# A change to a kernel

A Trainium2 kernel in raw Bass. Each change is traced through the code before it is run; then its result is given, and at the end why.

## The inputs

From the reference program:

~~~python
D_MODEL = 1024
BATCH = 1
SEQ = 256
DEPTH = 2
HEAD_DIM = 64
N_HEADS_A = D_MODEL // (2 * HEAD_DIM)
N_HEADS_B = D_MODEL // (2 * HEAD_DIM)
N_HEADS_C = D_MODEL // (2 * HEAD_DIM)
A_WIDTH = N_HEADS_A * HEAD_DIM
B_WIDTH = N_HEADS_B * HEAD_DIM
HYB_IN = 3 * A_WIDTH + 3 * B_WIDTH + N_HEADS_B
DIFF_QK = 2 * N_HEADS_C * HEAD_DIM
DIFF_V = N_HEADS_C * 2 * HEAD_DIM
D_FF = 2816
CONV_WIDTH = 3
ROPE_THETA = 10000.0
DILATED_PATTERNS = ((128, 1), (512, 4), (2048, 16))
BLOCK_Q = 128
NORM_EPS = 1e-6
SUBLN_EPS = 1e-5
N_EVEN = (DEPTH + 1) // 2
N_ODD = DEPTH // 2
GRID_W = 64
CTX_LEN = 256
N_EVEN_2 = (DEPTH + 1) // 2
N_ODD_2 = DEPTH // 2
BLK = 128
A_HEADS = 4
A_DIM = 128
A_WIDTH_2 = A_HEADS * A_DIM
A_CHUNK = 64
B_HEADS = 8
B_KV = 2
B_WIN = 128
C_HEADS = 8
C_KV = 2
D_HEADS = 8
NA_ROWS = 8
NA_COLS = 16
MIX_WIDTH = A_WIDTH_2 + B_HEADS * HEAD_DIM
EPS = 1e-6
NEG = -1e30
EVEN_COLS = sum(EVEN_SPLITS)
ODD_COLS = sum(ODD_SPLITS)
f32 = jnp.float32
def setup_inputs(seed=0):
    out = dict(first_inputs(seed))
    for name, value in second_inputs(seed + 1).items():
        if name != "x":
            out[name + "_2"] = value
    return out
def setup_inputs(seed=0):
    import zlib
    import numpy as np
    out = dict(_drawn_inputs(seed))
    spreads = {}
    factors = {'final_norm': 2.917,
     'diff_subln': 4.789,
     'ffn_conv_b': 7.195,
     'norm_g_2': 8.0,
     'ffn_conv_b_2': 8.0,
     'mlstm_head_g_2': 22.856,
     'swa_qk_g_2': 8.0,
     'swa_sink_2': 8.0,
     'gqa_qk_g_2': 8.0,
     'na_qk_g_2': 8.0,
     'na_rpb_2': 21.46}
    for name, (base, spread) in spreads.items():
        noise = np.random.default_rng([zlib.crc32(name.encode()), seed]).standard_normal(out[name].shape)
        drawn = base * np.exp(spread * noise) if base else spread * noise
        out[name] = jnp.asarray(drawn.astype(out[name].dtype))
    for name, factor in factors.items():
        out[name] = (out[name] * factor).astype(out[name].dtype)
    return out
~~~

## The kernel

This version passes the check below. Parts that the changes do not touch are left out, as marked.

~~~python
import math
from contextlib import ExitStack
import numpy as np
import concourse.bass as bass
from concourse import mybir
ALU = mybir.AluOpType
ACT = mybir.ActivationFunctionType
F32 = mybir.dt.float32
F32R = mybir.dt.float32r
AX_X = mybir.AxisListType.X
P = 128
D = 1024
KT = D // P
DH = 64
NH = 8
FF = 2816
FC = FF // P
SEQ = 256
TT = 4
CTX, LAT, ALL = (0, 1), (2, 3), (0, 1, 2, 3)
# ... lines 21 to 24 left out
HIGHS = 4
# ... lines 26 to 28 left out
EPS, SUB_EPS = 1e-6, 1e-5
# ... lines 30 to 52 left out
    first = np.clip(col - 8, 0, 48)
# ... lines 54 to 73 left out
        self.name, self.eng, self.sem, self.noted, self.n = name, eng, sem, noted, 0
    def one(self, step=None):
        self.n += 1
        if step is not None:
            self.note(step)
        return 1
    def note(self, step):
        self.noted[step] = self.n
def program(nc, io, out, known, noted, debug=None):
    with ExitStack() as ctx:
        base = -(-nc.sbuf_base // 32) * 32
        used = [0]
        def sb(name, width, dtype=F32, over=None):
            at = used[0] if over is None else over
            if over is None:
                used[0] += -(-width // 8) * 8
            return nc.alloc_sbuf_tensor_at(name, [P, width], dtype, offset=base + 4 * at)
# ... lines 91 to 105 left out
        work = sb("work", 4608)
# ... lines 107 to 109 left out
        final_g = sb("final_g", D)
        head_g = sb("head_g", 512)
        sub_g = sb("sub_g", 8)
        qk_g = sb("qk_g", 3 * P)
# ... lines 114 to 120 stand in the diff
        acol = sb("acol", 2 * 2 * 16)
        gbias = sb("gbias", 4)
        fbias = sb("fbias", 1)
        stat = sb("stat", 64)
# ... lines 125 to 129 left out
        spread = sb("spread_rstd", 512)
        squared = sb("head_squares", 512)
        lam_in = work[:, 1024:1280]
        psum = [ctx.enter_context(nc.psum_tensor(f"bank{i}", [P, 512], F32)) for i in range(8)]
        def sem(name):
            return ctx.enter_context(nc.semaphore(name))
        tensor_done, vector_done, scalar_done, gpsimd_done = sem("tensor_done"), sem("vector_done"), sem("scalar_done"), sem("gpsimd_done")
# ... lines 137 to 146 left out
        SEM = {"T": tensor_done, "V": vector_done, "A": scalar_done, "G": gpsimd_done}
        def done(*step):
            return known.get(step, 0)
        def const(name, a=0, b=None, rows=slice(0, P)):
            o, w = AT[name]
            return con[rows, o + a:o + (w if b is None else b)]
        ident = const("ident")
        xt = x_t[:, :].rearrange("p (t d) -> p t d", t=TT)
        nTh = nt_high[:, :].rearrange("p (k t) -> p k t", k=KT)
        nTl = nt_low[:, :].rearrange("p (k t) -> p k t", k=KT)
# ... lines 157 to 159 left out
        def pick(n, row, rows=slice(0, P)):
            return const("ident", row, row + 1, rows).to_broadcast([n, P])
        stream, halves, first_half, first_slot = [], [], {}, {}
# ... lines 163 to 195 left out
        OUT_CUTS = cuts_of(1024)
# ... lines 197 to 202 left out
        def add_up(ph, w, ada=None):
# ... lines 204 to 216 left out
        def add_down_halves(ph, w, ada=()):
# ... lines 218 to 248 left out
        def take_half(T):
            m = Count.half
            Count.half += 1
            u, raw, high = halves[m]
            T.eng.wait_ge(gpsimd_done, done("G", "low", m))
            return high(whigh[:, m % HIGHS, :]), raw(wlow[:, u % SLOTS, :]), m
        def half_read(T, i, m):
            i.then_inc(tensor_done, T.one(("T", "half", m)))
            u = halves[m][0]
            if m + 1 == len(halves) or halves[m + 1][0] != u:
                T.note(("T", "slot", u))
        def ahead(A, upto):
            while Count.high < min(upto, len(halves)):
                m = Count.high
                Count.high += 1
                u, raw, high = halves[m]
                A.eng.wait_ge(slot_full[u % SLOTS], 16 * (u // SLOTS + 1))
                if m >= HIGHS:
                    A.eng.wait_ge(tensor_done, done("T", "half", m - HIGHS))
                A.eng.activation(high(whigh[:, m % HIGHS, :]), raw(wslot[:, u % SLOTS, :]), ACT.Copy).then_inc(scalar_done, A.one(("A", "high", m)))
# ... lines 269 to 274 left out
        def product(T, out_, left, right, first, last):
            (lh, ll), (rh, rl) = left, right
            T.eng.matmul(out_, lh, rh, start=first, stop=False)
            T.eng.matmul(out_, ll, rh, start=False, stop=False)
            return T.eng.matmul(out_, lh, rl, start=False, stop=last)
# ... lines 280 to 284 left out
        def squares_A(A, ph, parts):
            for step, bank, t, a, b in parts:
                A.eng.wait_ge(SEM[step[0]], done(*step))
                for c in range(a, b, 512):
                    A.eng.activation(psum[bank][:, 0:512], xt[:, t, c:c + 512], ACT.Square, scale=D ** -0.5,
                                     accum_out=stat[:, 2 * t + c // 512:2 * t + c // 512 + 1]).then_inc(scalar_done, A.one(("A", ph, "squares", step[3])))
                    A.eng.wait_ge(scalar_done, A.n)
        def rstd_V(V, ph, tiles):
            t0, n = tiles[0], len(tiles)
            s2 = stat[:, 2 * t0:2 * t0 + 2 * n].rearrange("p (t h) -> p t h", h=2)
            V.eng.wait_ge(vector_done, V.n)
            V.eng.scalar_tensor_tensor(out=stat[:, 16:16 + n], in0=s2[:, :, 0], scalar=EPS, in1=s2[:, :, 1], op0=ALU.add, op1=ALU.add).then_inc(vector_done, V.one())
            V.eng.wait_ge(vector_done, V.n)
            V.eng.reciprocal(stat[:, 16:16 + n], stat[:, 16:16 + n]).then_inc(vector_done, V.one(("V", ph, "inverse")))
            V.eng.wait_ge(scalar_done, done("A", ph, "rstd"))
        def rstd_A(A, ph, tiles):
            n = len(tiles)
            A.eng.wait_ge(vector_done, done("V", ph, "inverse"))
            A.eng.activation(stat[:, 24:24 + n], stat[:, 16:16 + n], ACT.Sqrt).then_inc(scalar_done, A.one(("A", ph, "rstd")))
        def norm_A(A, ph, tiles):
            rstd_A(A, ph, tiles)
            A.eng.wait_ge(scalar_done, A.n)
            for j in range(1, len(tiles), 2):
                A.eng.activation(XN[j], xt[:, tiles[j], :], ACT.Copy, scale=stat[:, 24 + j:25 + j]).then_inc(scalar_done, A.one(("A", ph, "xn", j)))
        def norm_V(V, ph, tiles):
            rstd_V(V, ph, tiles)
            for j in range(0, len(tiles), 2):
                V.eng.tensor_scalar(XN[j], xt[:, tiles[j], :], stat[:, 24 + j:25 + j], None, ALU.mult).then_inc(vector_done, V.one(("V", ph, "xn", j)))
        def norm_T(T, ph, tiles):
            for j in range(len(tiles)):
                e = "VA"[j % 2]
                T.eng.wait_ge(SEM[e], done(e, ph, "xn", j))
                for k in range(KT):
                    i = T.eng.transpose(psum[k][:, j * P:(j + 1) * P], XN[j][:, k * P:(k + 1) * P], ident)
                    if j == len(tiles) - 1:
                        i.then_inc(tensor_done, T.one(("T", ph, "k", k)))
        TMP = [gate[:, 1024:1536], gate[:, 1536:2048]]
        def span(tiles):
            return slice(tiles[0] * P, (tiles[-1] + 1) * P)
        def warm_T(T, bank, count):
            for _ in range(count):
                T.eng.matmul(psum[bank][:, 0:P], ident, ident, start=True, stop=True)
        SPREAD = 3
        turned_k = lambda k: psum[4 + k % 4][:, k // 4 * SEQ:k // 4 * SEQ + SEQ]
        def turn_x_T(T, ph, x_ph, half, free=()):
            for e, step in free:
                T.eng.wait_ge(SEM[e], done(*step))
            for j, t in enumerate(LAT):
                T.eng.wait_ge(vector_done, done("V", x_ph, "x", 2 * half + j))
                for k in range(4 * half, 4 * half + 4):
                    i = T.eng.transpose(turned_k(k)[:, j * P:(j + 1) * P], xt[:, t, k * P:(k + 1) * P], ident)
            i.then_inc(tensor_done, T.one(("T", ph, "turned", half)))
        def front_T(T, ph, x_ph):
            if x_ph != "setup":
                turn_x_T(T, ph, x_ph, 1)
            if x_ph not in ("setup", "1.0 ffn down", "1.1 ffn down"):
# ... lines 341 to 355 stand in the diff
            V.eng.tensor_copy(spread[:, 0:SEQ], psum[SPREAD][:, 0:SEQ]).then_inc(vector_done, V.one())
            V.eng.wait_ge(vector_done, V.n)
            for k in range(KT + 1):
                if k < KT:
                    a, b = which(k, 1)
                    V.eng.scalar_tensor_tensor(out=turned_k(k), in0=turned_k(k), scalar=a, in1=spread[:, 0:SEQ],
                                               op0=ALU.mult, op1=ALU.mult).then_inc(vector_done, V.one(("V", ph, "features", k)))
                if k >= 1:
# ... lines 364 to 366 left out
                    high = nTh[:, q, span(LAT)].bitcast(F32)
                    if b is None:
                        V.eng.tensor_tensor(nTl[:, q, span(LAT)], turned_k(q), high, ALU.subtract).then_inc(vector_done, V.one(("V", ph, "low", q)))
# ... lines 370 to 382 stand in the diff
                if b is None:
                    A.eng.activation(nTh[:, k, span(LAT)], turned_k(k), ACT.Copy).then_inc(scalar_done, A.one(("A", ph, "high", k)))
                else:
# ... lines 386 to 393 stand in the diff
                if k < KT:
                    V.eng.wait_ge(tensor_done, done("T", ph, "k", k))
                    for s in sorted({t // 2 for t in tiles}):
                        lo = [j for j, t in enumerate(tiles) if t // 2 == s][0] * P
                        dst, src = TMP[k % 2][:, lo:lo + SEQ], psum[k][:, lo:lo + SEQ]
# ... lines 399 to 401 left out
                            V.eng.tensor_scalar(dst, src, a, None, ALU.mult).then_inc(vector_done, V.one(("V", ph, "features", k)))
                        else:
                            V.eng.tensor_scalar(dst, src, a, b, ALU.mult, ALU.add).then_inc(vector_done, V.one(("V", ph, "features", k)))
# ... lines 405 to 410 left out
        def norm_evac_A(A, ph, tiles):
            for k in range(KT):
                A.eng.wait_ge(vector_done, done("V", ph, "features", k))
                A.eng.activation(nTh[:, k, span(tiles)], TMP[k % 2][:, 0:len(tiles) * P], ACT.Copy).then_inc(scalar_done, A.one(("A", ph, "high", k)))
        def pieces_of(cuts, tiles_of, reader):
            out_ = []
            for c, (a, b) in enumerate(cuts):
# ... lines 418 to 425 stand in the diff
                    half, q = h4 // 2, h4 % 2
                    for p in mine:
                        bank = p["n"] % banks
                        if h4 == 0 and p["n"] >= banks:
                            o = pieces[p["n"] - banks]
                            T.eng.wait_ge(SEM[o["reader"]], done(o["reader"], ph, "piece", o["n"]))
# ... lines 432 to 446 left out
                            i.then_inc(tensor_done, T.one(("T", ph, "piece", p["n"])))
# ... lines 448 to 457 left out
                    E.eng.wait_ge(tensor_done, done("T", ph, "piece", p["n"]))
# ... lines 459 to 462 left out
                        E.eng.tensor_copy(to, view(src)).then_inc(E.sem, E.one(("V", ph, "piece", p["n"])))
                    else:
                        E.eng.wait_ge(E.sem, E.n)
                        E.eng.activation(to, view(src), func).then_inc(E.sem, E.one(("A", ph, "piece", p["n"])))
# ... lines 467 to 472 left out
        def residual_V(V, ph, parts, gated, first=0, end=None):
            for n, (step, bank, t, a, b) in list(enumerate(parts))[first:end]:
                V.eng.wait_ge(tensor_done, done(*step))
                src = psum[bank][:, 0:b - a]
                if gated:
                    s = t // 2
                    V.eng.tensor_tensor(src, src, gate[:, s * D + a:s * D + b], ALU.mult).then_inc(vector_done, V.one())
                V.eng.wait_ge(vector_done, V.n)
                V.eng.tensor_tensor(xt[:, t, a:b], xt[:, t, a:b], src, ALU.add).then_inc(vector_done, V.one(("V", ph, "x", n)))
# ... lines 482 to 553 left out
            i.then_inc(tensor_done, T.one(("T", ph, "turn", g)))
        def turns_T(T, ph, groups, banks=tuple(range(8)), needs=()):
            for g in range(len(groups)):
                turn_T(T, ph, groups, g, banks, needs if g == 0 else ())
        def turns_evac(E, ph, groups, which, banks=tuple(range(8))):
# ... lines 559 to 562 left out
                E.eng.wait_ge(tensor_done, done("T", ph, "turn", g))
# ... lines 564 to 567 left out
                        E.eng.tensor_copy(dst, src).then_inc(E.sem, E.one(("V", ph, "turn", g)))
                    else:
                        E.eng.wait_ge(E.sem, E.n)
                        E.eng.tensor_scalar(dst, src, scale, None, ALU.mult).then_inc(E.sem, E.one(("V", ph, "turn", g)))
                else:
                    E.eng.wait_ge(E.sem, E.n)
                    E.eng.activation(dst, src, ACT.Copy, scale=scale).then_inc(E.sem, E.one(("A", ph, "turn", g)))
        NB, PROBS, TURN, OUT, CLOSE, LOW = 4, 2, 3, 4, 5, 7
# ... lines 576 to 589 left out
                    i.then_inc(tensor_done, T.one(("T", ph, "scores", s)))
# ... lines 591 to 597 left out
                    i.then_inc(tensor_done, T.one(("T", ph, "turn", q)))
# ... lines 599 to 612 left out
                    i.then_inc(tensor_done, T.one(("T", ph, "out", q)))
        def att_V(V, ph, jobs, aside={}):
# ... lines 615 to 620 left out
                    V.eng.wait_ge(tensor_done, done("T", ph, "scores", s))
                    mn = mxs[:, s % NB:s % NB + 1]
                    if s >= NB:
                        V.eng.wait_ge(tensor_done, done("T", ph, "turn", s - NB))
# ... lines 625 to 657 left out
        def att_A(A, ph, jobs, aside={}):
# ... lines 659 to 676 left out
                    A.eng.wait_ge(tensor_done, done("T", ph, "turn", q))
                    if q >= NB:
                        A.eng.wait_ge(tensor_done, done("T", ph, "out", q - NB))
# ... lines 680 to 684 left out
                    A.eng.wait_ge(tensor_done, done("T", ph, "out", q))
# ... lines 686 to 706 left out
        def in_T(T, ph, cuts, pieces, normed, between={}):
# ... lines 708 to 730 left out
                            i.then_inc(tensor_done, T.one(("T", ph, "piece", p["n"])))
# ... lines 732 to 746 left out
                            E.eng.wait_ge(tensor_done, done("T", ph, "piece", p["n"]))
# ... lines 748 to 758 left out
        def out_T(T, ph, tiles, banks, free, left, ready, gates=None, early=None):
# ... lines 760 to 782 left out
                                i.then_inc(tensor_done, T.one(("T", ph, "piece", n)))
                            yield
        def out_V(V, ph, tiles, banks, gated=False):
# ... lines 786 to 791 left out
                                V.eng.wait_ge(tensor_done, done("T", ph, "piece", n))
# ... lines 793 to 798 left out
                                V.eng.tensor_tensor(cols, cols, psum[banks[n]][:, :], ALU.add).then_inc(vector_done, V.one(("V", ph, "x", n)))
                            yield
        def out_A(A, ph, tiles, banks, gates=None):
# ... lines 802 to 818 left out
        SCORES, TURNED, SUMMED = (4, 5), 6, 7
# ... lines 820 to 842 left out
                i.then_inc(tensor_done, T.one(("T", ph, "turn", q, heads[-1])))
# ... lines 844 to 854 left out
                    i.then_inc(tensor_done, T.one(("T", ph, "side", s)))
# ... lines 856 to 872 left out
                                    i.then_inc(tensor_done, T.one(("T", ph, "scores", s, x)))
# ... lines 874 to 900 left out
                    i.then_inc(tensor_done, T.one(("T", ph, "out", q)))
                    T.note(("T", ph, "sum", j["group"]))
                yield
        def pair_V(V, ph, steps, way, aside={}):
# ... lines 905 to 909 left out
                        V.eng.wait_ge(tensor_done, done("T", ph, "turn", s - RT - 1, 1))
# ... lines 911 to 914 left out
                        V.eng.wait_ge(tensor_done, done("T", ph, "scores", s, x))
# ... lines 916 to 928 left out
                    V.eng.scalar_tensor_tensor(out=j["low"], in0=j["view"](psum[TURNED]), scalar=j["scale"], in1=j["high"].bitcast(F32),
                                               op0=ALU.mult, op1=ALU.subtract).then_inc(vector_done, V.one(("V", ph, "side", s)))
# ... lines 931 to 1113 left out
        def up_V_both(V, ph, n, tap):
            for f in range(FC):
                for u in range(2):
# ... lines 1117 to 1123 left out
                    V.eng.scalar_tensor_tensor(out=c[:, :, 0:SEQ - 1], in0=g[:, :, 1:], scalar=tap(u, 2, f),
                                                      in1=c[:, :, 0:SEQ - 1], op0=ALU.mult, op1=ALU.add).then_inc(vector_done, V.one())
# ... lines 1126 to 1129 left out
                V.eng.wait_ge(scalar_done, done("A", ph, "silu", f))
                V.eng.wait_ge(vector_done, V.n)
# ... lines 1132 to 1138 stand in the diff
            if up in WITH_ADA:
                T.eng.wait_ge(vector_done, done("V", up, "rows", 0))
            else:
                T.eng.wait_ge(vector_done, done("V", up, "low", FC - 3 if n > SEQ else FC - 2))
            tok = lambda j: slice(j * P, (j + 1) * P)
            k = len(tiles)
            for half in range(2):
                for f0 in range(0, FC, 2):
# ... lines 1147 to 1152 stand in the diff
                        early(T)
                    wh, wl, m = take_half(T)
                    for c in range(2):
                        f = f0 + c
                        if half == 0:
                            T.eng.wait_ge(vector_done, done("V", up, "low", f))
# ... lines 1159 to 1165 left out
        def ahead_and_squares(A, ph, parts, steps, count):
            A.eng.wait_ge(scalar_done, A.n)
            A.eng.activation(stat[:, 32:33], const("ident", 0, 1), ACT.Sqrt).then_inc(scalar_done, A.one())
            per = len(parts) * steps // count
# ... lines 1170 to 1175 stand in the diff
            g, k = tile // KT, tile % KT
            n = ADA_N * layer + tile
# ... lines 1178 to 1185 left out
        def ada_rows_V(V, ph, layer, groups):
            V.eng.wait_ge(adab_in, 16 * 8 * 2)
            for g in groups:
                V.eng.wait_ge(tensor_done, done("T", ph, "rows", g))
                for j in range(4):
                    r = slice(32 * j, 32 * j + 2 + 2 * layer)
                    m = mod[r, g * 512:(g + 1) * 512]
                    V.eng.wait_ge(vector_done, V.n)
                    V.eng.tensor_tensor(m, psum[4 + g][r, :], m, ALU.add).then_inc(vector_done, V.one())
                V.note(("V", ph, "rows", g))
# ... lines 1196 to 1209 left out
        def ada_cols_V(V, ph, layer):
# ... lines 1211 to 1217 left out
            for m, w in enumerate((1, 3)):
                g3 = veccol[:, 32 + layer * 16 + m * 8:32 + layer * 16 + m * 8 + 8].rearrange("p (k o) -> p k o", o=1).to_broadcast([P, KT, 2])
                V.eng.wait_ge(vector_done, V.n)
                V.eng.scalar_tensor_tensor(
# ... lines 1222 to 1227 stand in the diff
                for half in range(2):
                    g, j = idx // 2, (idx % 2) * 2 + half
                    r = slice(32 * j, 32 * j + 4)
# ... lines 1231 to 1233 left out
            i.then_inc(tensor_done, T.one(("T", ph, "gates")))
# ... lines 1235 to 1574 left out
        def lay(kind, layer, k):
            base = {"attn": 0, "ffn": 16}[kind] + layer * 8 + k
            return veccol[:, base:base + 1]
# ... lines 1578 to 1580 left out
        def tap2(layer):
            def c(u, j, f):
                o = (2 + 2 * layer) * 88 + 44 * j + 22 * u + f
                return convcol[:, o:o + 1]
            return c
# ... lines 1586 to 1592 stand in the diff
            T.eng.wait_ge(x_in, 16 * 2)
            for half in range(2):
                for j, t in enumerate(LAT):
                    for k in range(4 * half, 4 * half + 4):
                        i = T.eng.transpose(turned_k(k)[:, j * P:(j + 1) * P], xt[:, t, k * P:(k + 1) * P], ident)
            i.then_inc(tensor_done, T.one(("T", "1.0 norm", "turned")))
# ... lines 1599 to 1607 left out
        def first_A(A):
            A.eng.wait_ge(vector_done, done("V", "setup", "eps"))
            A.eng.activation(stat[:, 32:33], lam[:, 6:7], ACT.Sqrt).then_inc(scalar_done, A.one())
            A.eng.wait_ge(x_in, 16 * 2)
            for t in LAT:
                for half in range(2):
                    A.eng.wait_ge(scalar_done, A.n)
                    A.eng.activation(psum[2][:, :], xt[:, t, half * 512:half * 512 + 512], ACT.Square, scale=D ** -0.5,
# ... lines 1616 to 1622 stand in the diff
                m = T.eng.transpose(psum[4][:, (i - 4) * 88:(i - 3) * 88], crow[i], const("ident", 0, 88, slice(0, 88)))
            m.then_inc(tensor_done, T.one(("T", "setup", "cols")))
        def setup_V(V):
# ... lines 1626 to 1629 left out
            pr = work[:, 2048:2176].rearrange("p (a e) -> p a e", a=2)
            V.eng.tensor_tensor(pr, l4[:, :, 0, :], l4[:, :, 1, :], ALU.mult).then_inc(vector_done, V.one())
# ... lines 1632 to 1638 stand in the diff
            V.eng.wait_ge(scalar_done, done("A", "setup", "exps"))
            V.eng.tensor_tensor(lam[:, 5:6], lam[:, 3:4], lam[:, 2:3], ALU.subtract).then_inc(vector_done, V.one())
            V.eng.wait_ge(vector_done, V.n)
            V.eng.tensor_scalar(lam[:, 4:5], lam[:, 5:6], LAM_INIT, None, ALU.subtract).then_inc(vector_done, V.one())
        def setup_A(A):
            A.eng.wait_ge(vector_done, done("V", "setup", "cols"))
# ... lines 1645 to 1650 left out
            for t in CTX:
                for half in range(2):
                    A.eng.wait_ge(scalar_done, A.n)
                    A.eng.activation(qkt[:, 4096:4608], xt[:, t, half * 512:half * 512 + 512], ACT.Square, scale=D ** -0.5,
                                     accum_out=stat[:, 2 * t + half:2 * t + half + 1]).then_inc(scalar_done, A.one())
        def ada_bias_load(act):
            for layer in range(2):
                for j in range(4):
                    for s in range(2):
                        src = io["ada_b_2"][layer:layer + 1, :].rearrange("o (g j n) -> o g j n", g=3, j=4)[:, :, j, :]
# ... lines 1661 to 1673 stand in the diff
            def gates_then_out_T(T):
                if gated:
                    gates_T(T, ph, gate_idx, streams, layer)
                proj_T(T, ph, OUT_CUTS, pieces, 8, {}, gates=ph if gated else None)
            pieces = pieces_of(OUT_CUTS, lambda c: tiles, lambda c, j: "V")
            parts = [(("T", ph, "piece", p["n"]), p["n"], p["t"], p["a"], p["b"]) for p in pieces]
# ... lines 1680 to 1682 left out
        def down_parts(ph, tiles):
            k = len(tiles)
            return [(("T", ph, "out", half), DOWN_BANKS[ph][k * half + j], t, 512 * half, 512 * half + 512) for half in range(2) for j, t in enumerate(tiles)]
        def ffn_phases(ph, norm, tiles, layer, block, gate_idx, mixed=None, following=None):
            n = len(tiles) * P
            lo = 512 - n
            up, down = ph + " up", ph + " down"
            nm, _, which = norm
# ... lines 1691 to 1699 left out
            if block == 1:
                tap = tap1(layer)
                phase(up, lambda T: (norm_T_(T), up_T(T, up, lo, n, True, nm)),
# ... lines 1703 to 1712 stand in the diff
                  lambda A: (norm_A_(A), up_A(A, up, n, (lambda u, f: tap(u, 1, f), lambda u, f: tap(u, 3, f)), True)), no_fence=unfenced)
            streams = sorted({t // 2 for t in tiles})
            def gates_then_down_T(T):
                if len(streams) == 1:
                    T.eng.wait_ge(vector_done, done("V", up, "low", FC - 3))
# ... lines 1718 to 1865 left out
        woven("1.1", ("1.1 norm", LAT, lambda k, s: (lay("attn", 1, k), None)), QKV_CUTS, plain(2, S2), {c: rope_1(S2) for c in (0, 1, 3, 4)},
              steps_1, lambda k: ("V", "1.1", "side", SUB_AT[k // 2]),
              [(16, 0), (8, 18), (24, 36), (0, 6), (8, 39), (8, 0)],
              aside_V={15: [lambda V: subln_sum_V(V, 0)], 16: [lambda V: subln_inverse_V(V, 0)],
                       29: [lambda V: subln_sum_V(V, 1)], 30: [lambda V: subln_inverse_V(V, 1)]},
# ... lines 1871 to 1889 stand in the diff
                d = kdup(t).rearrange("p (g two e) -> p g two e", g=2, two=2)
                for m in range(2):
# ... lines 1892 to 1896 left out
        def gained_V(V):
            quarters = lambda a: a.rearrange("p (m s q) -> p m s q", m=2, s=2)
            for g in GAINED:
                for j in range(2):
                    V.eng.tensor_tensor(gained_cos(g, j), AXIAL[j][0], gain(g), ALU.mult).then_inc(vector_done, V.one())
                    for s in range(2):
                        V.eng.tensor_tensor(quarters(gained_sin(g, j))[:, :, s, :], quarters(AXIAL[j][1])[:, :, s, :], quarters(gain(g))[:, :, 1 - s, :],
                                            ALU.mult).then_inc(vector_done, V.one())
            V.eng.tensor_tensor(near_g[:, :], gain(4), gain(5), ALU.mult).then_inc(vector_done, V.one())
# ... lines 1906 to 2057 left out
        woven("2.1", ("2.1 norm", ALL, shift_scale(1, 0)), ODD_CUTS, plain(0, S4), {c: headed[c][0] for c in headed},
              odd_steps, lambda k: ("V", "2.1", "split", k // 2) if k < 6 else ("V", "2.1", "group", k),
              [(16, 0), (8, 5), (32, 39), (8, 12), (8, 0)],
              after_V={**{c: [lambda V, c=c: roots[c][1](V, "2.1 in")] for c in headed}, odd_last: [split_V]},
              after_A={**{c: [roots[c][0]] for c in headed}, odd_last: [split_A]},
# ... lines 2063 to 2066 left out
        rows = lambda a: a.rearrange("(r n) -> r n", n=P)
        loads = [
            (con[:, P:NCONST], io["const"][:, P:NCONST]),
            (vrows[16:32, :], rows(io["ffn_norm"].rearrange("a n -> (a n)"))),
# ... lines 2071 to 2076 stand in the diff
            (qk_g[:, 0:P], bcast(io["swa_qk_g_2"], P)),
            (qk_g[:, P:2 * P], bcast(io["gqa_qk_g_2"], P)),
# ... lines 2079 to 2174 left out
~~~

## The check

Each version is built for the chip and then run in the instruction-level simulator with its race detector on. The run must end, and the outputs must be finite and agree with the reference within bounds. A version can fail by a data race, a semaphore race, a deadlock, NaN or inf, wrong values, a read of memory that it has not written, or a refusal by the build. The simulator fills memory that was never written with NaN and refuses most reads of bytes that still belong to an earlier tile.

## Change 1, to the kernel above

~~~diff
--- before.py
+++ after.py
@@ -114,7 +114,7 @@
         sink = sb("sink", NH)
         nsink = sb("nsink", NH)
         lam = sb("lam", 8)
-        veccol = sb("veccol", 80)
+        veccol = sb("veccol", 88)
         convcol = sb("convcol", 6 * 88)
         mod = sb("mod", 3 * 512)
         modcol = sb("modcol", 2 * 64)
@@ -341,15 +341,24 @@
                 T.eng.wait_ge(scalar_done, done("A", x_ph, "squares", 1))
             idle_bank = 1 if x_ph == "setup" else 2 if x_ph.endswith("down") else 0
             warm_T(T, idle_bank, 2 if x_ph == "setup" else 5)
+            spread_T(T, ph)
+            warm_T(T, idle_bank, 8)
+        def spread_T(T, ph):
             T.eng.wait_ge(vector_done, done("V", ph, "inverse"))
             for j in range(2):
                 i = T.eng.matmul(psum[SPREAD][:, j * P:(j + 1) * P], stat[:, 24 + j:25 + j].to_broadcast([P, P]), ident, start=True, stop=True)
             i.then_inc(tensor_done, T.one(("T", ph, "rstd")))
-            warm_T(T, idle_bank, 8)
         def front_V(V, ph, x_ph, which):
             s2 = stat[:, 4:8].rearrange("p (t h) -> p t h", h=2)
-            V.eng.wait_ge(scalar_done, done("A", x_ph, "squares", 1))
-            V.eng.tensor_scalar(stat[:, 16:18], s2[:, :, 0], EPS, None, ALU.add).then_inc(vector_done, V.one(("V", ph, "first")))
+            if ph == "2.0 norm":
+                g2 = stat[:, 48:52].rearrange("p (t h) -> p t h", h=2)
+                V.eng.wait_ge(scalar_done, done("A", x_ph, "squares", 3))
+                V.eng.scalar_tensor_tensor(out=stat[:, 36:38], in0=s2[:, :, 0], scalar=EPS, in1=s2[:, :, 1], op0=ALU.add, op1=ALU.add).then_inc(vector_done, V.one())
+                V.eng.wait_ge(vector_done, V.n)
+                V.eng.scalar_tensor_tensor(out=stat[:, 16:18], in0=stat[:, 36:38], scalar=EPS, in1=g2[:, :, 0], op0=ALU.mult, op1=ALU.add).then_inc(vector_done, V.one(("V", ph, "first")))
+            else:
+                V.eng.wait_ge(scalar_done, done("A", x_ph, "squares", 1))
+                V.eng.tensor_scalar(stat[:, 16:18], s2[:, :, 0], EPS, None, ALU.add).then_inc(vector_done, V.one(("V", ph, "first")))
             V.eng.wait_ge(scalar_done, done("A", ph, "root"))
             V.eng.reciprocal(stat[:, 24:26], stat[:, 24:26]).then_inc(vector_done, V.one(("V", ph, "inverse")))
             V.eng.wait_ge(tensor_done, done("T", ph, "rstd"))
@@ -370,13 +379,23 @@
                     else:
                         V.eng.scalar_tensor_tensor(out=nTl[:, q, span(LAT)], in0=turned_k(q), scalar=b, in1=high,
                                                    op0=ALU.add, op1=ALU.subtract).then_inc(vector_done, V.one(("V", ph, "low", q)))
+        def final_tokens_V(V, ph):
+            V.eng.wait_ge(scalar_done, done("A", ph, "final root"))
+            V.eng.reciprocal(stat[:, 40:42], stat[:, 40:42]).then_inc(vector_done, V.one())
+            V.eng.wait_ge(vector_done, V.n)
+            for j, t in enumerate(LAT):
+                V.eng.tensor_scalar(xt[:, t, :], work[:, j * D:(j + 1) * D], stat[:, 40 + j:41 + j], None, ALU.mult).then_inc(vector_done, V.one(("V", ph, "final tokens")))
         def front_A(A, ph, x_ph, which, next_ph):
             A.eng.wait_ge(vector_done, done("V", ph, "first"))
-            A.eng.wait_ge(scalar_done, done("A", x_ph, "squares", 3))
+            A.eng.wait_ge(scalar_done, done("A", x_ph, "gained" if ph == "2.0 norm" else "squares", 3))
             for j, t in enumerate(LAT):
-                A.eng.activation(stat[:, 24 + j:25 + j], stat[:, 2 * t + 1:2 * t + 2], ACT.Sqrt, bias=stat[:, 16 + j:17 + j]).then_inc(scalar_done, A.one(("A", ph, "root")))
+                last = stat[:, 49 + 2 * j:50 + 2 * j] if ph == "2.0 norm" else stat[:, 2 * t + 1:2 * t + 2]
+                A.eng.activation(stat[:, 24 + j:25 + j], last, ACT.Sqrt, bias=stat[:, 16 + j:17 + j]).then_inc(scalar_done, A.one(("A", ph, "root")))
             if x_ph == "setup":
                 ahead(A, first_half[next_ph] + 1)
+            if ph == "2.0 norm":
+                A.eng.activation(stat[:, 40:42], stat[:, 36:38], ACT.Sqrt).then_inc(scalar_done, A.one(("A", ph, "final root")))
+                ahead(A, first_half[next_ph] + HIGHS - 1)
             for k in range(KT):
                 a, b = which(k, 1)
                 A.eng.wait_ge(vector_done, done("V", ph, "features", k))
@@ -386,8 +405,44 @@
                     A.eng.activation(nTh[:, k, span(LAT)], turned_k(k), ACT.Identity, bias=b).then_inc(scalar_done, A.one(("A", ph, "high", k)))
                 if x_ph == "setup" and k in (1, 3, 5):
                     ahead(A, first_half[next_ph] + 2 + k // 2)
-                if x_ph != "setup" and k % 4 == 3:
+                if ph == "2.0 norm" and k == 1:
+                    ahead(A, first_half[next_ph] + HIGHS)
+                if x_ph != "setup" and ph != "2.0 norm" and k % 4 == 3:
                     ahead(A, first_half[next_ph] + HIGHS - 1 + k // 4)
+        context_k = lambda k: psum[(2, 3, 5, 6)[k % 4]][:, k // 4 * SEQ:k // 4 * SEQ + SEQ]
+        context_diag = lambda j: spread[:, SEQ + j * P:SEQ + (j + 1) * P]
+        def context_stats_V(V):
+            s2 = stat[:, 0:4].rearrange("p (t h) -> p t h", h=2)
+            V.eng.scalar_tensor_tensor(out=stat[:, 36:38], in0=s2[:, :, 0], scalar=EPS, in1=s2[:, :, 1], op0=ALU.add, op1=ALU.add).then_inc(vector_done, V.one())
+            V.eng.wait_ge(vector_done, V.n)
+            V.eng.reciprocal(stat[:, 36:38], stat[:, 36:38]).then_inc(vector_done, V.one(("V", "context", "inverse")))
+        def context_root_A(A):
+            A.eng.wait_ge(vector_done, done("V", "context", "inverse"))
+            A.eng.activation(stat[:, 40:42], stat[:, 36:38], ACT.Sqrt).then_inc(scalar_done, A.one(("A", "context", "root")))
+        def context_diag_V(V):
+            V.eng.wait_ge(scalar_done, done("A", "context", "root"))
+            for j in range(2):
+                V.eng.tensor_scalar(context_diag(j), ident, stat[:, 40 + j:41 + j], None, ALU.mult).then_inc(vector_done, V.one())
+            V.note(("V", "context", "diag"))
+        def context_turn_T(T):
+            T.eng.wait_ge(vector_done, done("V", "context", "diag"))
+            for k in range(KT):
+                for j in range(2):
+                    i = T.eng.matmul(context_k(k)[:, j * P:(j + 1) * P], xt[:, j, k * P:(k + 1) * P], context_diag(j), start=True, stop=True)
+            i.then_inc(tensor_done, T.one(("T", "context", "turned")))
+        def context_V(V, which):
+            V.eng.wait_ge(tensor_done, done("T", "context", "turned"))
+            for k in range(KT + 1):
+                if k < KT:
+                    a, b = which(k, 0)
+                    V.eng.tensor_scalar(context_k(k), context_k(k), a, b, ALU.mult, ALU.add).then_inc(vector_done, V.one(("V", "context", "features", k)))
+                if k >= 1:
+                    q = k - 1
+                    V.eng.wait_ge(scalar_done, done("A", "context", "high", q))
+                    V.eng.tensor_tensor(nTl[:, q, span(CTX)], context_k(q), nTh[:, q, span(CTX)].bitcast(F32), ALU.subtract).then_inc(vector_done, V.one(("V", "context", "low", q)))
+        def context_A(A, k):
+            A.eng.wait_ge(vector_done, done("V", "context", "features", k))
+            A.eng.activation(nTh[:, k, span(CTX)], context_k(k), ACT.Copy).then_inc(scalar_done, A.one(("A", "context", "high", k)))
         def norm_evac_V(V, ph, tiles, which):
             n = len(tiles) * P
             for k in range(KT + 1):
@@ -418,8 +473,38 @@
                 for j, t in enumerate(tiles_of(c)):
                     out_.append(dict(n=len(out_), c=c, j=j, t=t, a=a, b=b, reader=reader(c, j)))
             return out_
-        def proj_T(T, ph, cuts, pieces, banks, between, normed=None, gates=None):
-            for c, (a, b) in enumerate(cuts):
+        def first_cut_T(T, ph, normed, x_ph, cuts, pieces):
+            a, b = cuts[0]
+            taken, done_ = [], {}
+            T.eng.wait_ge(vector_done, done("V", "context", "low", KT - 1))
+            for tiles in (CTX, LAT):
+                for h4 in range(4):
+                    if tiles is CTX:
+                        taken.append(take_half(T))
+                    wh, wl, m = taken[h4]
+                    for p in pieces:
+                        if p["c"] != 0 or p["t"] not in tiles:
+                            continue
+                        if h4 == 0 and tiles is LAT:
+                            T.eng.wait_ge(vector_done, done("V", normed, "features", 0))
+                        for kk in range(2):
+                            k = 2 * h4 + kk
+                            if tiles is LAT:
+                                T.eng.wait_ge(vector_done, done("V", normed, "low", k))
+                            tok = slice(p["t"] * P, (p["t"] + 1) * P)
+                            i = product(T, psum[p["n"]][:, 0:b - a], (nTh[:, k, tok], nTl[:, k, tok]), (wh[:, kk, :], wl[:, kk, :]), k == 0, k == KT - 1)
+                        if p["j"] == 3:
+                            half_read(T, i, m)
+                            if h4 == 3:
+                                T.note(("T", ph, "piece", p["n"]))
+                        elif h4 == 3:
+                            i.then_inc(tensor_done, T.one(("T", ph, "piece", p["n"])))
+                    if tiles is CTX and h4 == 0:
+                        turn_x_T(T, normed, x_ph, 1)
+                    if tiles is CTX and h4 == 1:
+                        spread_T(T, normed)
+        def proj_T(T, ph, cuts, pieces, banks, between, normed=None, gates=None, first=0):
+            for c, (a, b) in list(enumerate(cuts))[first:]:
                 mine = [p for p in pieces if p["c"] == c]
                 for h4 in range(4):
                     wh, wl, m = take_half(T)
@@ -1132,7 +1217,7 @@
                 V.eng.tensor_tensor(up_hidden(ph, f, n), cbuf(f, 1, n), up_bank(ph, f, 0, n), ALU.mult).then_inc(vector_done, V.one(("V", ph, "product", f)))
             V.eng.wait_ge(vector_done, V.n)
             up_low_V(V, ph, FC - 1, n)
-        DOWN_BANKS = {"1.0 ffn down": (7, 4, 0, 1), "1.1 ffn down": (7, 4, 0, 1), "2.0 ffn down": (4, 5, 6, 7, 0, 1, 2, 3), "2.1 ffn down": (0, 1, 6, 7)}
+        DOWN_BANKS = {"1.0 ffn down": (7, 4, 0, 1), "1.1 ffn down": (7, 4, 2, 3), "2.0 ffn down": (4, 5, 6, 7, 0, 1, 2, 3), "2.1 ffn down": (0, 1, 6, 7)}
         def down_T(T, ph, up, tiles, middle=None, early=None):
             n = len(tiles) * P
             banks = DOWN_BANKS[ph]
@@ -1147,6 +1232,10 @@
                     if k == 4 and half == 0 and f0 == 4:
                         T.eng.wait_ge(vector_done, done("V", up, "low", FC - 1))
                         gates_T(T, ph, 5, [0, 1], 0, 0)
+                    if ph == "1.1 ffn down" and half == 0 and f0 == 6:
+                        context_turn_T(T)
+                    if ph == "1.1 ffn down" and half == 1 and f0 == 0:
+                        T.eng.wait_ge(vector_done, done("V", "context", "low", KT - 1))
                     if half == 1 and f0 == 8 and middle is not None:
                         middle(T)
                     if half == 1 and f0 == FC - 4 and early is not None:
@@ -1170,6 +1259,27 @@
             for c in range(count // steps):
                 ahead(A, first_half[ph] + steps * (c + 1) + HIGHS - (2 if c + 1 == count // steps else 0))
                 squares_A(A, ph, [(("V", ph, "x", n), bank, t, a, b) for n, (_, bank, t, a, b) in enumerate(parts)][c * per:(c + 1) * per])
+        gained = lambda j, c: work[:, j * D + 512 * c:j * D + 512 * c + 512]
+        def gained_tokens_V(V, ph, c):
+            V.eng.wait_ge(vector_done, V.n)
+            for j, t in enumerate(LAT):
+                V.eng.tensor_tensor(gained(j, c), xt[:, t, 512 * c:512 * c + 512], final_g[:, 512 * c:512 * c + 512], ALU.mult).then_inc(vector_done, V.one(("V", ph, "gained", 2 * c + j)))
+        def last_down_A(A, ph, parts):
+            A.eng.wait_ge(scalar_done, A.n)
+            A.eng.activation(stat[:, 32:33], const("ident", 0, 1), ACT.Sqrt).then_inc(scalar_done, A.one())
+            context_root_A(A)
+            for c in range(2):
+                for m in range(FC // 2):
+                    ahead(A, first_half[ph] + FC // 2 * c + m + 1 + HIGHS - (2 if c == 1 and m >= FC // 2 - 2 else 0))
+                    if c == 0 and 3 <= m < 7:
+                        context_A(A, 2 * m - 6)
+                        context_A(A, 2 * m - 5)
+                squares_A(A, ph, [(("V", ph, "x", n), bank, t, a, b) for n, (_, bank, t, a, b) in enumerate(parts)][2 * c:2 * c + 2])
+                for j in range(2):
+                    A.eng.wait_ge(vector_done, done("V", ph, "gained", 2 * c + j))
+                    A.eng.wait_ge(scalar_done, A.n)
+                    A.eng.activation(psum[parts[2 * c + j][1]][:, :], gained(j, c), ACT.Square, scale=D ** -0.5,
+                                     accum_out=stat[:, 48 + 2 * j + c:49 + 2 * j + c]).then_inc(scalar_done, A.one(("A", ph, "gained", 2 * c + j)))
         silu_c = st2[:, 64:80].rearrange("p (k s) -> p k s", s=2)
         silu_below = st2[:, 80:112].rearrange("p (k s) -> p k s", s=4)
         def ada_tile_T(T, ph, tile, layer):
@@ -1222,6 +1332,10 @@
                     out=acol[:, layer * 32 + m * 16:layer * 32 + (m + 1) * 16].rearrange("p (k s) -> p k s", s=2),
                     in0=modcol[:, layer * 64 + w * 16:layer * 64 + (w + 1) * 16].rearrange("p (k s) -> p k s", s=2),
                     scalar=1.0, in1=g3, op0=ALU.add, op1=ALU.mult).then_inc(vector_done, V.one())
+            if layer == 0:
+                tokens_a = acol[:, 0:16].rearrange("p (k s) -> p k s", s=2)[:, :, 1]
+                V.eng.wait_ge(vector_done, V.n)
+                V.eng.tensor_tensor(tokens_a, tokens_a, veccol[:, 80:88], ALU.mult).then_inc(vector_done, V.one())
         def gates_T(T, ph, idx, streams, layer, bank=4):
             n = 0
             for s in streams:
@@ -1586,7 +1700,7 @@
         phases = []
         def phase(name, T=None, V=None, A=None, no_fence=""):
             phases.append((name, {"T": T, "V": V, "A": A}, no_fence))
-        vrows, crow = work[0:80, 0:P], [work[0:88, P * (1 + i):P * (2 + i)] for i in range(6)]
+        vrows, crow = work[0:88, 0:P], [work[0:88, P * (1 + i):P * (2 + i)] for i in range(6)]
         def first_T(T):
             T.eng.wait_ge(ident_in, 16)
             warm_T(T, 1, 5)
@@ -1616,7 +1730,7 @@
                                      accum_out=stat[:, 2 * t + half:2 * t + half + 1]).then_inc(scalar_done, A.one(("A", "setup", "squares", 2 * half + t - 2)))
         def setup_T(T):
             T.eng.wait_ge(loaded, 16 * N_LOADS)
-            T.eng.transpose(psum[5][:, 0:80], vrows, const("ident", 0, 80, slice(0, 80)))
+            T.eng.transpose(psum[5][:, 0:88], vrows, const("ident", 0, 88, slice(0, 88)))
             for i in range(4):
                 T.eng.transpose(psum[6][:, i * 88:(i + 1) * 88], crow[i], const("ident", 0, 88, slice(0, 88)))
             for i in range(4, 6):
@@ -1632,7 +1746,7 @@
             V.eng.wait_ge(vector_done, V.n)
             V.eng.tensor_reduce(lam[:, 0:2], pr, AX_X, ALU.add).then_inc(vector_done, V.one(("V", "setup", "dots")))
             V.eng.wait_ge(tensor_done, done("T", "setup", "cols"))
-            V.eng.tensor_copy(veccol[:, 16:80], psum[5][:, 16:80]).then_inc(vector_done, V.one(("V", "setup", "vec")))
+            V.eng.tensor_copy(veccol[:, 16:88], psum[5][:, 16:88]).then_inc(vector_done, V.one(("V", "setup", "vec")))
             V.eng.tensor_copy(convcol[:, 0:352], psum[6][:, 0:352]).then_inc(vector_done, V.one())
             V.eng.tensor_copy(convcol[:, 352:528], psum[4][:, 0:176]).then_inc(vector_done, V.one(("V", "setup", "cols")))
         def setup_lambda_V(V):
@@ -1661,13 +1775,17 @@
                         dst = mod[32 * j + 2 * layer + s:32 * j + 2 * layer + s + 1, :]
                         act.dma_start(dst.rearrange("p (g n) -> p g n", g=3), src).then_inc(adab_in, 16)
         phase("setup", first_T, first_V, first_A)
+        def shift_scale(layer, m):
+            a, b = layer * 32 + m * 16, layer * 64 + 2 * m * 16
+            return lambda k, s: (acol[:, a + 2 * k + s:a + 2 * k + s + 1], modcol[:, b + 2 * k + s:b + 2 * k + s + 1])
         def proj_phase(ph, norm, cuts, tiles_of, dst, reader=lambda c, j: "VA"[j % 2], between={}, after_V={}, after_A={}):
             pieces = pieces_of(cuts, tiles_of, reader)
             banks = 7 if len(tiles_of(len(cuts) - 1)) == 4 else 6
             nm, tiles, which = norm
-            phase(ph, lambda T: (norm_T(T, nm, tiles), proj_T(T, ph, cuts, pieces, banks, between, nm)),
-                  lambda V: (norm_V(V, nm, tiles), norm_evac_V(V, nm, tiles, which), proj_read(V, ph, cuts, pieces, banks, dst, after_V)),
-                  lambda A: (norm_A(A, nm, tiles), norm_evac_A(A, nm, tiles), proj_read(A, ph, cuts, pieces, banks, dst, after_A)))
+            x_ph = "1.1 ffn down"
+            phase(ph, lambda T: (first_cut_T(T, ph, nm, x_ph, cuts, pieces), proj_T(T, ph, cuts, pieces, banks, between, nm, first=1)),
+                  lambda V: (front_V(V, nm, x_ph, which), final_tokens_V(V, nm), proj_read(V, ph, cuts, pieces, banks, dst, after_V)),
+                  lambda A: (front_A(A, nm, x_ph, which, ph), proj_read(A, ph, cuts, pieces, banks, dst, after_A)), no_fence="TVA")
         def out_phase(ph, tiles, gate_idx, layer=0):
             streams = sorted({t // 2 for t in tiles})
             gated = gate_idx is not None
@@ -1703,10 +1821,19 @@
                       lambda V: (norm_V_(V), up_V_causal(V, up, n, tap)),
                       lambda A: (norm_A_(A), up_A(A, up, n, (lambda u, f: tap(2, f), lambda u, f: tap(3, f)), False)), no_fence=unfenced)
                 early = None if following is None else lambda T: turn_x_T(T, following, down, 0, [("V", ("V", down, "cols"))])
-                phase(down, lambda T: down_T(T, down, up, tiles, lambda T: (T.eng.wait_ge(scalar_done, done("A", down, "squares", 1)), ada_cols_T(T, down, layer)), early),
-                      lambda V: (ada_rows_V(V, up, layer, (2,)), residual_V(V, down, down_parts(down, tiles), False, 0, 2), ada_cols_V(V, down, layer),
-                                 gained_V(V) if layer == 1 else None, residual_V(V, down, down_parts(down, tiles), False, 2)),
-                      lambda A: ahead_and_squares(A, down, down_parts(down, tiles), FC // 2, FC), no_fence="T")
+                down_T_ = lambda T: down_T(T, down, up, tiles, lambda T: (T.eng.wait_ge(scalar_done, done("A", down, "squares", 1)), ada_cols_T(T, down, layer)), early)
+                parts = down_parts(down, tiles)
+                if layer == 0:
+                    phase(down, down_T_,
+                          lambda V: (ada_rows_V(V, up, layer, (2,)), residual_V(V, down, parts, False, 0, 2), ada_cols_V(V, down, layer),
+                                     residual_V(V, down, parts, False, 2)),
+                          lambda A: ahead_and_squares(A, down, parts, FC // 2, FC), no_fence="T")
+                else:
+                    phase(down, down_T_,
+                          lambda V: (context_stats_V(V), ada_rows_V(V, up, layer, (2,)), context_diag_V(V), context_V(V, shift_scale(0, 0)),
+                                     residual_V(V, down, parts, False, 0, 2), gained_tokens_V(V, down, 0), ada_cols_V(V, down, layer),
+                                     gained_V(V), residual_V(V, down, parts, False, 2), gained_tokens_V(V, down, 1)),
+                          lambda A: last_down_A(A, down, parts), no_fence="T")
                 return
             tap = tap2(layer)
             phase(up, lambda T: (norm_T_(T), up_T(T, up, lo, n, False, nm)), lambda V: (norm_V_(V), up_V_both(V, up, n, tap)),
@@ -1871,19 +1998,7 @@
               aside_A={15: [lambda A: subln_root_A(A, 0)], 16: [lambda A: subln_scale_A(A, 0)],
                        29: [lambda A: subln_root_A(A, 1)], 30: [lambda A: subln_scale_A(A, 1)]},
               mixed="1.0 ffn down", following="1.1 norm2")
-        ffn_phases("1.1 ffn", ("1.1 norm2", LAT, lambda k, s: (lay("ffn", 1, k), None)), LAT, 1, 1, None, "1.1 out")
-        def final_A(A):
-            rstd_A(A, "final", LAT)
-            squares_A(A, "final", [(("V", "final", "x", j), j, t, 0, D) for j, t in enumerate(LAT)])
-        def final_V(V):
-            rstd_V(V, "final", LAT)
-            for j, t in enumerate(LAT):
-                V.eng.scalar_tensor_tensor(out=xt[:, t, :], in0=xt[:, t, :], scalar=stat[:, 24 + j:25 + j], in1=final_g[:, :],
-                                                  op0=ALU.mult, op1=ALU.mult).then_inc(vector_done, V.one(("V", "final", "x", j)))
-        phase("1 final", None, final_V, final_A)
-        def shift_scale(layer, m):
-            a, b = layer * 32 + m * 16, layer * 64 + 2 * m * 16
-            return lambda k, s: (acol[:, a + 2 * k + s:a + 2 * k + s + 1], modcol[:, b + 2 * k + s:b + 2 * k + s + 1])
+        ffn_phases("1.1 ffn", ("1.1 norm2", LAT, lambda k, s: (lay("ffn", 1, k), None)), LAT, 1, 1, None, "1.1 out", "2.0 norm")
         def dup_V(V, parts):
             V.eng.wait_ge(vector_done, V.n)
             for t, k in parts:
@@ -2071,6 +2186,7 @@
             (vrows[32:64, :], rows(io["norm_g_2"].rearrange("a b n -> (a b n)"))),
             (vrows[64:72, :], rows(io["c_ctx_2"])),
             (vrows[72:80, :], rows(io["c_2"][0])),
+            (vrows[80:88, :], rows(io["final_norm"])),
             (final_g[:, :], bcast(io["final_norm"], D)),
             (head_g[:, :], bcast(io["mlstm_head_g_2"], 512)),
             (sub_g[:, 0:1], io["diff_subln"].rearrange("o n -> n o")),
~~~

### Trace

1. The hunks, in order.
 - `veccol` grows from 80 to 88 columns.
 - `spread_T` is split out of `front_T`. `front_V` gains a "2.0 norm" branch using `stat[36:38]` and `stat[48:52]`.
 - `final_tokens_V` is new. `front_A` gains a branch with a "final root" into `stat[40:42]`.
 - The `context_*` helpers use PSUM banks 2, 3, 5, 6, `spread[256:512]`, and the CTX columns of `nTh`/`nTl`.
 - `first_cut_T` is new, and `proj_T` gets `first`.
 - `DOWN_BANKS["1.1 ffn down"]` becomes (7,4,2,3). `down_T` gets a context turn and a wait.
 - `gained_tokens_V` and `last_down_A` use `work[0:2048]`.
 - `tokens_a` is multiplied by `veccol[80:88]`. `vrows` becomes 88 rows, with a matching transpose, copy and load.
 - `proj_phase` is rewritten with `no_fence="TVA"`. The "1 final" phase is removed.

2. Setup. The load fills rows 80:88 of `vrows`, T waits `loaded, 16 * N_LOADS`, transposes 88 rows into `psum[5][:, 0:88]`, and V copies columns 16:88. `crow` starts at column 128, so there is no overlap with `vrows`. Growth is 32 bytes per partition. `veccol[80:88]` therefore holds the final gain as columns before it is used.

3. Algebra. With S the mean square of x, G that of x·g and r = 1/sqrt(S+EPS), normalising y = x·g·r gives x·g / sqrt(G + EPS/r²), so the addend is EPS·(S+EPS). The code forms `stat[36:38]` = S0+EPS+S1, then `stat[16:18]` = that·EPS + g0, and A takes the square root with g1 as input and that sum as bias. Index 48+2j+c matches g2[:, j, c]. The gain g enters once, through `tokens_a` with s=1, the stream that `which(k, 1)` reads. Final tokens are `work`·(1/sqrt(S+EPS)), with `work` = x·g. The values agree.

4. Context path. `matmul(context_k, xt[:, j, k...], context_diag(j))` yields features by tokens, scaled per token. `a, b = which(k, 0)` uses s=0, which `tokens_a` leaves alone. `stat[0:4]` is written by `setup_A`. A's "high" and V's "low" split the result. Each low waits "high" q, which itself follows "features" q, so the same-engine read after write is covered.

5. Does the 1.1 down phase deadlock? V computes stats, A the root, V the diag; T at half 0, f0=6 (half index 3) waits for the diag. A's m=3 call is `ahead(first+8)`, so index 7 waits for half 3, which T takes after the context turn. The turn needs only V's diag, which needs A's root, issued before the loop. Context high 6 and 7 come at m=6, after index 10, which waits half 6. T waits for context low 7 only after half index 10, whose high exists by then. The chain runs forward.

6. Do the context banks clash? `ada_rows_V` for group 2 reads bank 6 before `context_diag_V`, and T waits for the diag. The half 0 sums use 7 and 4. Half 1 starts banks 2 and 3 after context low 7, whose earlier V and A accesses are finished. These places are ordered.

7. Can A's new scratch writes into banks 7 and 4 meet T? After squares 0 and 1, A writes gained 0 into bank 7 and gained 1 into bank 4. `turn_x_T` for half 0 writes banks 4 to 7 at half 1, f0=18 (half index 20). Its explicit waits are "cols" and x 0, 1. By then T has taken halves 15 to 19. After c=0, A's `ahead` reached first+15, indices 0 to 14; index 15 is issued after gained 1. The Trainium skill's PSUM page states that the ScalarE queue is strict FIFO, and T reaches high 15 through the gpsimd "low" count, provided the low depends on that high, as its subtraction from raw requires. So the early turn is ordered.

8. The middle call is different: at f0=8 it runs before half 15 is taken and waits only for squares 1, then runs `ada_cols_T`. If that writes bank 7 or 4, nothing printed orders it against gained 0 and 1, and the PSUM page makes same-bank overlap an error. The wait on squares 1 hints at such a bank, but the early turn into banks 4 and 7 also needs that wait. The body of `ada_cols_T` is left out, so this stays open and is not a finding.

9. Half 1 ends in banks 2 and 3; A's squares and gained 2, 3 write there. In the next phase CTX pieces n=0, 1 go to banks 0 and 1, which are no longer down banks. `spread_T` writes bank 3 after V's "inverse", which follows A's "root", which waits gained 3. LAT pieces n=2, 3 go to banks 2 and 3 after "features" 0, which follows V's copy of bank 3 to `spread`. All are ordered. Pieces 4 to 6 reuse banks 4 to 6 after T has waited for low 7, the last read of the turned features.

10. Does `first_cut_T` starve on weights? It holds four halves before any release, and `HIGHS` is 4. `last_down_A` at m=8, c=1 has already reached first+24, two halves into the next phase. `front_A` adds index 2 before the features and index 3 at k=1. T needs index 3 only after `spread_T`, which it issues at h4=1, and features 0 and 1 depend on that spread and on the turn at h4=0. No cycle forms. `half_read` fires at j==3 in LAT only, in order 0 to 3, and the j=3 piece is noted on the same increment.

11. `final_tokens_V` overwrites `xt` LAT. T's half-1 turn precedes "rstd", which `front_V` waited for, and A's squares were waited for too. The removed final phase takes its `rstd` and square steps with it; their replacements are those of step 3. `gained_tokens_V` writes `work[0:2048]` during down and `final_tokens_V` reads it after. Whether the hidden buffer or the 2.0 projection destination lies in that range is on lines left out.

12. `stat` reuse. `stat[36:38]` and `stat[40:42]` serve the context first. V waited for the context root before its diag, and A's "final root" waits "first", which V issues after the diag. The new reuse is ordered.

13. No printed line yields a failure. The riskiest new access is A's gained write into banks 7 and 4; against the early turn it closes through highs 15 to 19 that T has already consumed, and against `ada_cols_T` it depends on an unseen bank. A pass is forecast, with a data race as the main alternative.

Verdict before the run: it passes the check (chance of passing: 62 in 100).

### Result

The version failed with a data race.

~~~text
PsumBankConflict: PSUM bank conflict (core 0): PE WRITE(bank4) and the earlier Activation WRITE(bank4) both use PSUM bank 4, partitions 0-31, and nothing orders them: the earlier instruction is Activation instruction #565 and engine PE is only synchronized with Activation instructions through #563.
Prior Instruction I-2014 : ACT Activation wait:S[scalar_done]>=562 out=[dt.float32@bank4_set:[[512, 128], [1, 512]], dt.float32@stat_78_set+50:[[64, 128], [1, 1]]] in=[dt.float32@work_60_set+1024:[[4608, 128], [1, 512]], 0, 0.03125, 0] func=ActivationFunctionType.Square  update:S[scalar_done]++1
Current Instruction I-9526 :  PE Matmult wait:S[vector_done]>=552 out=[dt.float32@bank4_set:[[512, 128], [1, 2]]] in=[dt.float32@con_63_set+2:[[3328, 4], [1, 2]], dt.float32@mod_73_set:[[1536, 4], [1, 128]]] start_tensor_calc=True stop_tensor_calc=True tile_size=(32, 128) tile_position=(0, 0) 
~~~

## Trying a fix

Step 8 left this open. `ada_cols_T` for layer 1 (I-9526, selecting from `con` at +2) writes bank 4 after waiting only for "squares" 1, Activation #563. #565 is gained 1: `work` +1024, `stat` +50, bank `parts[1][1]` = 4. T must wait for gained 1, which also covers gained 0 in bank 7.

~~~diff
--- before.py
+++ after.py
@@ -1822,5 +1822,5 @@
                       lambda A: (norm_A_(A), up_A(A, up, n, (lambda u, f: tap(2, f), lambda u, f: tap(3, f)), False)), no_fence=unfenced)
                 early = None if following is None else lambda T: turn_x_T(T, following, down, 0, [("V", ("V", down, "cols"))])
-                down_T_ = lambda T: down_T(T, down, up, tiles, lambda T: (T.eng.wait_ge(scalar_done, done("A", down, "squares", 1)), ada_cols_T(T, down, layer)), early)
+                down_T_ = lambda T: down_T(T, down, up, tiles, lambda T: (T.eng.wait_ge(scalar_done, done("A", down, "gained" if layer == 1 else "squares", 1)), ada_cols_T(T, down, layer)), early)
                 parts = down_parts(down, tiles)
                 if layer == 0:
~~~

Gained 1 follows gained 0 on A, so the later wait orders both scratch writes before `ada_cols_T`; layer 0 keeps its old step. No cycle forms: gained 1 needs highs through index 14, hence half 10, and V's `gained_tokens_V` for c=0, issued before `ada_cols_V`. T has passed half 14 by then. The remaining risk is a second fault in left-out lines, such as a user of `work[0:2048]` in the unfenced next phase. Chance of passing: 72 in 100.

The patched version passed the check.

The run confirms that the later wait removes the race; the patched version was not run on a chip. Layer 0 keeps its wait. Given up is the overlap of `ada_cols_T` with the gained squares. The cause states as fact that I-9526 comes from `ada_cols_T` and that #563 is squares 1: the first rests on a left-out body, the second on the issue order. The pass fits both.

## Why change 1 failed

The rule is on the Trainium skill's PSUM page: a TensorE write and a ScalarE write in one bank and quadrant need an order even at disjoint columns. Before the change, squares 1 was the last Activation use of its bank before the middle call, since `ahead_and_squares` wrote its later squares, 2 and 3, to other banks, so the guard sufficed.

A chip would be at risk: overlapping accesses raise `PSUM_COLLISION`, and a late 512-column scratch write could also overwrite the columns.

The trace in hindsight. Step 8 found the place and then set it aside: "nothing printed orders it against gained 0 and 1", yet "this stays open and is not a finding". It explained the guard away by saying that the early turn "also needs that wait", which goes against step 7: that step had already ordered the turn after gained 1, and so after squares 1, through highs 15 to 19, provided that each low depends on its high, which is on lines left out.

The printed code leans the other way. The middle call waits for squares 1, the write to bank 4, immediately before `ada_cols_T`, at f0=8. The turn comes ten f0 later with its own entry `("V", ("V", down, "cols"))`, which by its name makes it wait for the reader of the columns. Both fit columns that live in banks 4 to 7. That bank 4 is one of them stood in the message alone.

Step 13 then forecast a pass over an access that it had not shown to be ordered. The count in step 7 holds: half 15 is taken after the middle call, so its high orders nothing there. Step 5 holds for the down phase as well, and the longer wait of the patched version closes no cycle.

To carry over. When a change adds a later access to a PSUM bank, check every wait that guarded the bank by naming its former last access on that engine: each must be moved to the new last access, or another chain of waits must order the new access with the next engine's read or write in the same quadrants of the bank.
